# A change to a kernel

A Trainium2 kernel in Tile. Each change is traced through the code before it is run; then its result is given, and at the end why.

## The inputs

From the reference program:

~~~python
D_MODEL = 1024
BATCH = 1
SEQ = 1024
DEPTH = 1
DEC_BATCH = 8
DEC_SEQ = 1
PAST_LEN = 8192
PAGE_SIZE = 128
EXPAND = 2
D_INNER = EXPAND * D_MODEL
HEAD_DIM = 64
N_HEADS = D_INNER // HEAD_DIM
N_GROUPS = 8
HEADS_PER_GROUP = N_HEADS // N_GROUPS
D_STATE = 128
CONV_WIDTH = 4
CONV_DIM = D_INNER + 2 * N_GROUPS * D_STATE
CHUNK = 128
POOL_DIM = D_MODEL
POOL_WINDOWS = (2, 4, 8, 16)
N_POOL_GROUPS = len(POOL_WINDOWS)
POOL_GROUP_DIM = POOL_DIM // N_POOL_GROUPS
POOL_BUF = max(POOL_WINDOWS) - 1
D_FF = -(-8 * D_MODEL // (3 * 256)) * 256
IN_WIDTHS = (D_INNER, CONV_DIM, N_HEADS, POOL_DIM, D_MODEL, D_MODEL)
IN_DIM = sum(IN_WIDTHS)
EPS = 1e-6
kernel_name = 'hybrid_ssd_pool_gated_decoder_step'
_drawn_inputs = setup_inputs
def setup_inputs(seed: int = 0) -> dict:
    key = jax.random.key(seed)
    ks = jax.random.split(key, 24)
    f32 = jnp.float32
    nrm = lambda k, s, sc: jax.random.normal(k, s, f32) * sc
    gain = lambda k, n: 1.0 + nrm(k, (DEPTH, n), 0.05)
    dt0 = jnp.exp(jax.random.uniform(ks[10], (DEPTH, N_HEADS), f32, np.log(1e-3), np.log(1e-1)))
    return {
        'x_prompt': nrm(ks[0], (BATCH, SEQ, D_MODEL), 1.0),
        'x_sample': nrm(ks[1], (DEC_BATCH, DEC_SEQ, D_MODEL), 1.0),
        'state_conv': nrm(ks[2], (DEPTH, DEC_BATCH, CONV_WIDTH - 1, CONV_DIM), 1.0),
        'state_ssm': nrm(ks[3], (DEPTH, DEC_BATCH, N_HEADS, HEAD_DIM, D_STATE), 0.1),
        'state_pool': nrm(ks[4], (DEPTH, DEC_BATCH, POOL_BUF, POOL_DIM), 1.0),
        'norm_mix_pre': gain(ks[5], D_MODEL),
        'norm_mix_post': gain(ks[6], D_MODEL),
        'norm_ffn_pre': gain(ks[7], D_MODEL),
        'norm_ffn_post': gain(ks[8], D_MODEL),
        'w_in': nrm(ks[9], (DEPTH, D_MODEL, IN_DIM), D_MODEL ** -0.5),
        'conv_w': nrm(ks[11], (DEPTH, CONV_WIDTH, CONV_DIM), CONV_WIDTH ** -0.5),
        'conv_b': nrm(ks[12], (DEPTH, CONV_DIM), 0.01),
        'dt_bias': dt0 + jnp.log(-jnp.expm1(-dt0)),
        'a_log': jnp.log(jax.random.uniform(ks[13], (DEPTH, N_HEADS), f32, 1.0, 16.0)),
        'd_skip': 1.0 + nrm(ks[14], (DEPTH, N_HEADS), 0.1),
        'ssm_norm': gain(ks[15], D_INNER),
        'w_pool_group': nrm(ks[16], (DEPTH, N_POOL_GROUPS, POOL_GROUP_DIM, POOL_GROUP_DIM), POOL_GROUP_DIM ** -0.5),
        'pool_scale': 1.0 + nrm(ks[17], (DEPTH, POOL_DIM), 0.1),
        'w_branch_a': nrm(ks[18], (DEPTH, D_INNER, D_MODEL), D_INNER ** -0.5),
        'w_branch_b': nrm(ks[19], (DEPTH, POOL_DIM, D_MODEL), POOL_DIM ** -0.5),
        'w_out': nrm(ks[20], (DEPTH, D_MODEL, D_MODEL), D_MODEL ** -0.5),
        'w_ffn_in': nrm(ks[21], (DEPTH, D_MODEL, 2 * D_FF), D_MODEL ** -0.5),
        'w_ffn_out': nrm(ks[22], (DEPTH, D_FF, D_MODEL), D_FF ** -0.5),
    }
def setup_inputs(seed=0):
    import zlib
    import numpy as np
    out = dict(_drawn_inputs(seed))
    spreads = {}
    factors = {'conv_b': 3.791}
    for name, (base, spread) in spreads.items():
        noise = np.random.default_rng([zlib.crc32(name.encode()), seed]).standard_normal(out[name].shape)
        drawn = base * np.exp(spread * noise) if base else spread * noise
        out[name] = __import__('jax').numpy.asarray(drawn.astype(out[name].dtype))
    for name, factor in factors.items():
        out[name] = (out[name] * factor).astype(out[name].dtype)
    return out
~~~

## The kernel

This version passes the check below. Parts that the changes do not touch are left out, as marked.

~~~python
from contextlib import ExitStack
import concourse.bass as bass
import concourse.tile as tile
from concourse import mybir
from concourse.masks import make_identity
from concourse._compat import with_exitstack
F32 = mybir.dt.float32
F32R = mybir.dt.float32r
AF = mybir.ActivationFunctionType
ALU = mybir.AluOpType
AX = mybir.AxisListType
PSUM = bass.MemoryType.PSUM
DRAM = bass.MemoryType.DRAM
P = 128
SEQ = 1024
NS = 8
T = SEQ + NS
W = T // 3
KT = 8
TH = [slice(i * W, (i + 1) * W) for i in range(3)]
G = 8
# ... lines 22 to 24 left out
UW = 1060
CW = 1056
SOFF = 1027
# ... lines 28 to 30 left out
LTH = (slice(0, 384), slice(384, 768), slice(768, T))
LTOK = (0, 128, 136)
NR = 36
WOUT = [(tuple(range(8)), (4, 5, 6, 7)), ((7, 6, 5, 4, 0, 1, 2, 3), ())]
Q = T // 4
QS = [slice(i * Q, (i + 1) * Q) for i in range(4)]
TOKQ = (0, 128, 130)
FILL = 4
UNITS = [u for i in range(FILL, NFF) for u in [(i, (0, 1))] + [(i - FILL, (1,))] * (i < 2 * FILL)]
PRODS = (("pj", "B11"), ("Sy", "B21"), ("pj", "T2"), ("T", "T1"), ("Sy", "B22"), ("pj", "T3"), ("pj", "T4"))
AHEAD = 4
PN0 = (1, 2, 3, 4, 5, 6, 8, 8, 10, 11, 11, 11)
PN1 = (0, 1, 4, 6, 6, 8, 9, 11, 13, 14)
XE = ((0, 0, 1, 1, 0, 0, 1, 1), (0, 0, 1, 1, 1, 0, 1, 1))
XA = ((1, 1, 1, 1), (0, 1, 1, 1))
FFE = (0, 0, 0, 0, 0, 0, 0, 0)
WSQ = (0, 1, 0, 0)
# ... lines 48 to 53 stand in the diff
WZ, WX, WB, WC, WU, WGA, WGB = 0, 16, 32, 40, 48, 56, 64
def schedule(main, side, at, extra=(), run=None):
    for n, _ in enumerate(main):
        for i, m in enumerate(extra):
            if m == n:
                run(i)
        for _ in range(at.count(n)):
# ... lines 61 to 73 stand in the diff
@with_exitstack
def layer_kernel(ctx: ExitStack, tc: tile.TileContext, xT, wi, wdt, wpool, wba, wbb, wo, wfi,
                 wff, wfo, pp, rows, prevc, prevp, sssm,
                 yT, o_conv, o_ssmp, o_ssms, o_poolp, o_pools):
    nc = tc.nc
    sync, act, dve, pool, pe = nc.sync, nc.scalar, nc.vector, nc.gpsimd, nc.tensor
    const = ctx.enter_context(tc.tile_pool(name="const", bufs=1))
# ... lines 81 to 110 stand in the diff
        for i, (order, kept) in enumerate(WOUT):
            for ob in order:
                if i == 0 or ob not in WOUT[0][1]:
                    want(("wo", i, ob), wo[ob], eng=pool if i else dve, rows_=ob in kept)
        for j in range(FILL):
            for i in range(2):
                want(("ff", j, i), wfi[j, i], eng=dve if FFE[2 * j + i] else pool)
        for j, _ in UNITS:
            for i in range(2):
                want(("fr", j, i), wfi[j, i], raw="big" if i else "wr")
        for s in range(len(SLICES)):
            for i in range(2 if s == 0 else 4):
                want(("fo", s, i), wff[i] if s == 0 else wfo[s - 1, i], rows_=s == len(SLICES) - 1)
    stage = {"raw": [], "split": {}, "nd": 0, "ns": 0, "nu": 0}
    def w_dma():
        i = stage["nd"]
        if i < len(plan):
# ... lines 128 to 133 stand in the diff
            stage["raw"].append(raw)
            stage["nd"] += 1
    def w_split():
        i = stage["ns"]
        if i < len(plan) and plan[i][5] is None:
            _, _, n, eng, rows_, _ = plan[i]
            raw = stage["raw"].pop(0)
            if rows_:
                wh, wl = row(n, F32R, "wh"), row(n, F32R, "wl")
            else:
                wh = wp.tile([P, n], F32R, name="wh", tag="wh", bufs=2)
                wl = wp.tile([P, n], F32R, name="wl", tag="wl", bufs=2)
            act.copy(out=wh, in_=raw)
            eng.tensor_tensor(out=wl, in0=raw, in1=wh, op=ALU.subtract)
            stage["split"][i] = (wh, wl)
            stage["ns"] += 1
            w_dma()
    def load_w(*key):
        i = stage["nu"]
        assert plan[i][0] == key, (plan[i][0], key)
        if stage["ns"] <= i:
            w_split()
        stage["nu"] += 1
        w_split()
        return stage["split"].pop(i)
    def load_raw(*key):
        i = stage["nu"]
        assert plan[i][0] == key and stage["ns"] == i, (plan[i][0], key)
        stage["nu"] += 1
        stage["ns"] += 1
# ... lines 164 to 170 stand in the diff
    load_x(0)
    plan_weights()
    w_dma()
    w_dma()
    load_x(1)
    load_x(2)
    ppt = const.tile([P, NPP], F32, name="ppt")
    act.dma_start(out=ppt, in_=pp)
    rbc = const.tile([P, 64], F32, name="rbc")
    act.dma_start(out=rbc, in_=rows.unsqueeze(0).broadcast_to([P, 64]))
    eps1 = const.tile([P, 1], F32, name="eps1")
    dve.memset(eps1, EPS)
    root = const.tile([P, 1], F32, name="root")
    act.activation(out=root, in_=eps1, func=AF.Sqrt)
    eps4 = const.tile([P, 1], F32, name="eps4")
    dve.memset(eps4, 4 * EPS)
    ones = const.tile([P, P], F32, name="ones")
    dve.memset(ones, 1.0)
    ident = const.tile([P, P], F32, name="ident")
    make_identity(nc, ident)
    tri = const.tile([P, P], F32, name="tri")
# ... lines 192 to 196 left out
    hcw = const.tile([P, 160], F32, name="hcw")
# ... lines 198 to 201 left out
        pe.matmul(out, wh, xh, start=start, stop=False)
        pe.matmul(out, wh, xl, start=False, stop=False)
        return pe.matmul(out, wl, xh, start=False, stop=stop)
    def sum_cols(bk, src, toks=TOK, c0=0):
        for i, off in enumerate(toks):
            pe.matmul(bk[:, c0 + i:c0 + i + 1], src[:, off:off + P], ones[:, 0:1], start=True, stop=True)
    def rstd_diag(bk, scale, epst, n=3):
# ... lines 209 to 225 left out
        ob = bank("T")
# ... lines 227 to 234 left out
    xh = [None] * KT
    xl = [None] * KT
# ... lines 237 to 250 left out
    def in_scale(th, rB):
        los = []
        sl = TH[th]
# ... lines 254 to 266 left out
    def in_units(wts, th, mids=()):
# ... lines 268 to 276 left out
    def in_unit(wt, th):
        return in_units([wt], th)[0]
    def load_in(blk):
        return load_w("in", blk)
# ... lines 281 to 284 left out
    def pool_proj(gi, first=False):
        us = [row(UW, name="U") for _ in range(2)]
        for U in us:
            pool.memset(U[:, 0:16], 0.0)
        if first:
            sacc = in_squares(0)
            w_split()
            dgs = in_rstd(sacc)
        def evac(kb, th, pt):
            act.copy(out=us[kb][:, 16 + th * W:16 + (th + 1) * W], in_=pt)
        if first:
            nxt = [in_squares(1), None]
            fence = []
            rB = rstd_spread(dgs, fence=fence)
            with tc.issue_after(fence[0]):
                ws = [load_in(WU + 2 * gi)]
            hi = in_scale(0, rB)
            with tc.issue_after(hi):
                ws.append(load_in(WU + 2 * gi + 1))
            for th in range(3):
                if th == 0:
                    nxt[1] = in_squares(2)
                dg, fence = [], []
                pts = in_units(ws, th, {} if th == 2 else {MIDS[0]: lambda: dg.extend(in_rstd(nxt[th])),
                                                           MIDS[1]: lambda: in_scale(th + 1, rstd_spread(dg, fence=fence)),
                                                           MIDS[2]: lambda: dt_mm(th)})
                for kb in range(2):
                    evac(kb, th, pts[kb])
        else:
            ws = [load_in(WU + 2 * gi + kb) for kb in range(2)]
            for kb in range(2):
                for th in range(3):
                    evac(kb, th, in_unit(ws[kb], th))
        return us
    def pool_group(gi, us):
        w = 2 << gi
        ds = []
        for kb in range(2):
            blk = 2 * gi + kb
            U = us[kb]
            pv = const.tile([P, NS, 16], F32, name="pv", tag="pv", bufs=1)
# ... lines 326 to 342 left out
            ss = const.tile([P, NS], F32, name="ss", tag="ss", bufs=2)
            dve.reduce_sum(out=ss, in_=pv[:, :, 16 - w:16], axis=AX.X)
            dve.tensor_copy(out=a[:, 16 + SEQ:16 + T], in_=ss)
            d = pp2[i]
            dve.scalar_tensor_tensor(out=d[:, w - 1:T], in0=a[:, 16 + w - 1:16 + T], scalar=1.0 / w,
                                     in1=U[:, 16 + w - 1:16 + T], op0=ALU.mult, op1=ALU.subtract)
            dve.tensor_tensor(out=d[:, :w - 1], in0=a[:, 16:16 + w - 1], in1=icnt[:, :w - 1], op=ALU.mult)
            dve.tensor_tensor(out=d[:, :w - 1], in0=d[:, :w - 1], in1=U[:, 16:16 + w - 1], op=ALU.subtract)
            ds.append(d)
        return ds
    def pool_split(ds):
        dh, dl = [], []
        for d in ds:
            h = row(dt=F32R, name="dh")
            act.copy(out=h, in_=d[:, :T])
            l = row(dt=F32R, name="dl")
            dve.tensor_tensor(out=l, in0=d[:, :T], in1=h, op=ALU.subtract)
            dh.append(h)
            dl.append(l)
        return dh, dl
    def pool_mix(gi, dh, dl):
        wh, wl = load_w("pool", gi)
        for ob in range(2):
# ... lines 366 to 372 stand in the diff
                act.activation(out=yb[:, TH[th]], in_=pt[:, :W], func=AF.Copy, scale=pcol(PP_PSC, blk))
            sync.dma_start(out=s_yb[blk], in_=yb)
    dtT = const.tile([P, 9, 32], F32, name="dtT")
    wend = const.tile([P, 8, 32], F32, name="wend")
    acT = const.tile([P, 8, 32], F32, name="acT")
    cd = const.tile([P, 8, 32], F32, name="cd")
    dts = const.tile([P, 2, P], F32, name="dts")
    s_ac = dram.tile([8, 32, P], F32, name="s_ac")
    s_ea = dram.tile([8, 32, P], F32, name="s_ea")
    s_dt = dram.tile([2, 2, P], F32, name="s_dt")
    id4 = const.tile([P, 32], F32, name="id4")
    d4 = row(name="d4")
    wdr = row(256, name="wdr")
    def dt_setup():
        act.dma_start(out=wdr, in_=wdt.rearrange("p k c -> p (k c)"))
        dve.tensor_tensor(out=id4, in0=ident[:, 0:32], in1=ident[:, 32:64], op=ALU.add)
        for q4 in (64, 96):
            dve.tensor_tensor(out=id4, in0=id4, in1=ident[:, q4:q4 + 32], op=ALU.add)
    def dt_mm(th):
        pt = bank(("y", "S", "y")[th])
        for kk in range(2):
            for q4 in range(4):
                k = kk * 4 + q4
                pe.matmul(pt[q4 * 32:(q4 + 1) * 32, :W], wdr[:, k * 32:(k + 1) * 32], x_rows[k][:, TH[th]],
                          start=(kk == 0), stop=(kk == 1))
        return act.copy(out=d4[:, TH[th]], in_=pt[:, :W]).ins
    def dt_phase(cp):
        pd = bank("T")
        for c in range(9):
            cs = slice(c * P, (c + 1) * P) if c < 8 else slice(T - P, T)
            pe.matmul(pd[:, c * 32:(c + 1) * 32], d4[:, cs], id4, start=True, stop=True)
        x3 = row(288, name="dx")
        xv = x3.rearrange("p (c h) -> p c h", h=32)
        dve.tensor_tensor(out=xv, in0=pd[:, :288].rearrange("p (c h) -> p c h", h=32),
                          in1=rbc[:, 0:32].unsqueeze(1).broadcast_to([P, 9, 32]), op=ALU.add)
        e1 = row(288, name="e1")
        s = row(288, name="s1")
        dve.scalar_tensor_tensor(out=e1, in0=x3, scalar=-1.0, in1=x3, op0=ALU.mult, op1=ALU.max)
        act.activation(out=e1, in_=e1, func=AF.Exp, scale=-1.0)
        dve.tensor_scalar(out=s, in0=e1, scalar1=2.0, scalar2=None, op0=ALU.add)
        dve.reciprocal(out=s, in_=s)
        dve.tensor_tensor(out=s, in0=e1, in1=s, op=ALU.mult)
        q = row(288, name="q1")
        dve.tensor_tensor(out=q, in0=s, in1=s, op=ALU.mult)
        h = row(288, name="h1")
        dve.tensor_scalar(out=h, in0=q, scalar1=1.0 / 17, scalar2=None, op0=ALU.mult)
        for n in (15, 13, 11, 9, 7, 5, 3):
            dve.scalar_tensor_tensor(out=h, in0=h, scalar=1.0 / n, in1=q, op0=ALU.add, op1=ALU.mult)
        dve.scalar_tensor_tensor(out=h, in0=h, scalar=1.0, in1=s, op0=ALU.add, op1=ALU.mult)
        dve.tensor_scalar(out=x3, in0=x3, scalar1=0.0, scalar2=None, op0=ALU.max)
        dve.scalar_tensor_tensor(out=dtT.rearrange("p c h -> p (c h)"), in0=h, scalar=2.0, in1=x3,
                                 op0=ALU.mult, op1=ALU.add)
        an = const.tile([P, 32], F32, name="an")
        with tc.issue_after(cp):
            act.activation(out=an, in_=rbc[:, 32:64], func=AF.Exp)
        dve.tensor_scalar(out=an, in0=an, scalar1=-1.0, scalar2=None, op0=ALU.mult)
        return an
    def dt_phase2(an):
# ... lines 431 to 439 left out
        act.copy(out=acf, in_=b1[:, 0:256])
# ... lines 441 to 457 left out
        for q_ in range(2):
            dve.tensor_copy(out=dsc[:, q_], in_=dsd[:, q_])
        b4 = bank("T")
        for q_ in range(2):
            for r2 in range(2):
                i = q_ * 2 + r2
                pe.transpose(b4[:16, i * P:(i + 1) * P], dsc[:, q_, r2, :], ident)
        dr = row(32, name="dr")
        drv = dr[:16].rearrange("p (i b) -> p i b", i=4)
        dve.tensor_copy(out=drv, in_=b4[:16].rearrange("p (i t) -> p i t", i=4)[:, :, P - NS:])
        sync.dma_start(out=s_dt.rearrange("q r (h b) -> h (q r) b", b=NS), in_=drv)
# ... lines 469 to 491 stand in the diff
    ssacc = const.tile([P, T], F32, name="ssacc")
    rBs = ssacc
    srd = [None]
    def ssm_rms(th, step):
        if step == 0:
            bk = bank("T")
            sum_cols(bk, ssacc[:, TH[th]])
            srd[0] = rstd_diag(bk, 1.0 / 2048, eps4)
        else:
            act.copy(out=ssacc[:, TH[th]], in_=rstd_spread(srd[0]))
# ... lines 502 to 516 stand in the diff
                if th < 2:
                    act.copy(out=U[:, 3 + th * W:3 + (th + 1) * W], in_=pt)
                else:
                    act.copy(out=U[:, 3 + 2 * W:3 + SEQ], in_=pt[:, :W - NS])
                    act.copy(out=us[:, :, 3], in_=pt[:, W - NS:])
                if th < 2:
                    yield
            pool.tensor_copy(out=cs[:, j].rearrange("p (b k) -> p b k", k=3),
# ... lines 525 to 540 stand in the diff
        for j in range(2):
            wt = load_in(WZ + 2 * g + j)
            Z = row(name="Z")
            d[f"z{j}"] = Z
            for th in range(3):
                pt = in_unit(wt, th)
                act.activation(out=Z[:, TH[th]], in_=pt, func=AF.Tanh, scale=0.5)
                dve.scalar_tensor_tensor(out=Z[:, TH[th]], in0=Z[:, TH[th]], scalar=1.0, in1=pt,
                                         op0=ALU.add, op1=ALU.mult)
# ... lines 550 to 576 stand in the diff
        return S[:, SOFF:SOFF + 32].rearrange("p (b k) -> p b k", k=4)[:, :, 0]
    def ssd(g):
        d = grp[g]
        SB, SC, SX = d["B"], d["C"], (d["x0"], d["x1"])
        tb = bank("T")
        bcs = sp.tile([P, 2, NS], F32, name="bcs", tag="bcs", bufs=1)
        for i, S in enumerate((SB, SC)):
            pool.tensor_copy(out=bcs[:, i], in_=samples(S))
        pe.transpose(tb[:16, 0:P], bcs.rearrange("p a b -> p (a b)"), ident)
        bcr = sp.tile([16, P], F32, name="bcr", tag="bcr", bufs=1)
        act.copy(out=bcr, in_=tb[:16, 0:P])
        sync.dma_start(out=s_bc[g].rearrange("a (b n) -> (a b) n", n=P), in_=bcr)
        Y = [row(name="Y") for _ in range(2)]
        hs = slice(4 * g, 4 * g + 4)
        pend = [None, None]
        hst = [None]
        eA = [None]
        def stage1(c):
            cs = slice(c * P, (c + 1) * P)
            tb = bank("T")
# ... lines 597 to 611 left out
            for h in range(R):
                act.activation(out=E[:, h], in_=E[:, h], func=AF.Relu, scale=-1.0,
                               bias=acT[:, c, 4 * g + h:4 * g + h + 1])
# ... lines 615 to 659 left out
        dst = {}
        def v3(t):
            return t.rearrange("p (b n) -> p b n", n=P)
        def decode(a, step):
            hp = 2 * g + a
            if step == 0:
# ... lines 666 to 676 left out
                dst[a] = (st, tmp)
            elif step == 1:
                st, tmp = dst[a]
                dve.tensor_tensor(out=st, in0=st, in1=tmp, op=ALU.add)
                sync.dma_start(out=o_ssms[hp], in_=v3(st))
                pool.tensor_tensor(out=tmp, in0=st, in1=bc[1], op=ALU.mult)
            else:
                st, tmp = dst.pop(a)
                ys = sp.tile([P, NS], F32, name="ys", tag="ys", bufs=1)
                dve.reduce_sum(out=ys, in_=v3(tmp), axis=AX.X)
                dve.scalar_tensor_tensor(out=Y[a][:, SEQ:T], in0=samples(SX[a]), scalar=pcol(PP_D, hp), in1=ys,
                                         op0=ALU.mult, op1=ALU.add)
        st1 = {}
        for u in range(2 * NCH + 2):
            if u % 2 == 0 and u < 2 * NCH:
                st1[u // 2] = stage1(u // 2)
            if u >= 3 and u % 2 == 1:
                c = (u - 3) // 2
# ... lines 695 to 700 stand in the diff
        for a in range(2):
            blk = 2 * g + a
            dve.tensor_tensor(out=Y[a], in0=Y[a], in1=d[f"z{a}"], op=ALU.mult)
            sync.dma_start(out=s_y[blk], in_=Y[a])
            if blk == 0:
                act.activation(out=ssacc, in_=Y[a], func=AF.Square)
            else:
                q = row(name="q")
                act.activation(out=q, in_=Y[a], func=AF.Square)
                pool.tensor_tensor(out=ssacc, in0=ssacc, in1=q, op=ALU.add)
        d.clear()
        yield
    quarters = [("a", q) for q in range(4)] + [("b", q) for q in range(2)]
    qraw = {}
    def load_quarter(i):
        kind, q = quarters[i]
        src = s_y if kind == "a" else s_yb
        qraw[i] = []
        for j in range(4):
            r_ = row(name="qr")
            sync.dma_start(out=r_, in_=src[4 * q + j])
            qraw[i].append(r_)
        nxt_q[0] = ([], [])
    def split_quarter(i, j):
        kind, q = quarters[i]
        r_ = qraw[i][j]
        h = row(dt=F32R, name="qh")
        l = row(dt=F32R, name="ql")
        if kind == "b":
            act.copy(out=h, in_=r_)
            dve.tensor_tensor(out=l, in0=r_, in1=h, op=ALU.subtract)
        else:
            gain = pcol(PP_GSSM, 4 * q + j)
            act.activation(out=h, in_=r_, func=AF.Copy, scale=gain)
            dve.scalar_tensor_tensor(out=l, in0=r_, scalar=gain, in1=h, op0=ALU.mult, op1=ALU.subtract)
        nxt_q[0][0].append(h)
        nxt_q[0][1].append(l)
# ... lines 738 to 755 stand in the diff
        return lp.tile([P, n], dt, name=name, tag="big")
    m = [None] * KT
    mh = [None] * 8
    ml = [None] * 8
    def part(rows_, name, q4, k):
        i = q4 * 2 + k // 4
        if rows_[i] is None:
            rows_[i] = row(dt=F32R, name=name)
        return rows_[i][:, k % 4 * Q:k % 4 * Q + Q]
    for qi, (kind, q) in enumerate(quarters):
        qh, ql = nxt_q[0]
        for obp in range(4):
            wh, wl = load_w("br", qi, obp)
            if obp == 0 and qi + 1 < len(quarters):
                load_quarter(qi + 1)
            for o2 in range(2):
                ob = 2 * obp + o2
                if 3 <= ob <= 6 and qi + 1 < len(quarters):
# ... lines 774 to 779 stand in the diff
                        gt = big(n, "gl")
                        sync.dma_start(out=gt, in_=(s_ga if kind == "a" else s_gb)[ob][:, sl])
                    pt = bank("pj")[:, :n]
                    for k in range(4):
                        bs = slice(k * 256 + o2 * P, k * 256 + o2 * P + P)
                        mm3(pt, wh[:, bs], wl[:, bs], qh[k][:, sl], ql[k][:, sl], k == 0, k == 3)
                    if qi == 0:
                        act.copy(out=m[ob][:, sl], in_=pt)
                    elif kind == "a":
                        dve.tensor_tensor(out=m[ob][:, sl], in0=m[ob][:, sl], in1=pt, op=ALU.add)
                        if q == 3:
                            dve.scalar_tensor_tensor(out=gt, in0=gt, scalar=1.0, in1=rBs[:, sl],
                                                     op0=ALU.add, op1=ALU.mult)
                            dve.tensor_tensor(out=m[ob][:, sl], in0=m[ob][:, sl], in1=gt, op=ALU.mult)
                    else:
                        dve.scalar_tensor_tensor(out=gt, in0=gt, scalar=1.0, in1=pt,
                                                 op0=ALU.add, op1=ALU.mult)
                        dve.tensor_tensor(out=m[ob][:, sl], in0=m[ob][:, sl], in1=gt, op=ALU.add)
                        if q == 1:
                            hi, lo = part(mh, "mh", pi, ob), part(ml, "ml", pi, ob)
# ... lines 800 to 812 left out
    def load_xr(c):
        xr[c] = []
        for i in range(4):
            r_ = row(name="xr")
            sync.dma_start(out=r_.rearrange("p (o t) -> p o t", o=2), in_=xT[:, 2 * i:2 * i + 2, chunk(c)])
            xr[c].append(r_)
    def sq_add(src, sl, first, eng=pool):
# ... lines 820 to 832 left out
    def wout_pass(c):
        order, kept = WOUT[c]
        for i, ob in enumerate(order):
            wh, wl = keep.pop(ob) if ob in keep else load_w("wo", c, ob)
# ... lines 837 to 840 left out
            dst = mo[c][ob // 2][:, ob % 2 * H2:ob % 2 * H2 + H2]
            for p in range(2):
                pt = bank("pj")[:, :Q]
# ... lines 844 to 850 left out
    B = [{}, {}]
    def operand(c, name, k):
        if name in ("B11", "B12"):
            rs, o = B[c][name], k
        elif name in ("B22", "B21"):
            rs, o = B[c]["B2"][k // 2], k % 2 * 2 + (name == "B22")
        else:
            rs, o = B[c]["T"][k // 2 * 2 + (name in ("T2", "T4"))], k % 2 + 2 * (name in ("T3", "T4"))
        return tuple(r_[:, o * Q:(o + 1) * Q] for r_ in rs)
    def pair(name):
        return row(dt=F32R, name=name + "h"), row(dt=F32R, name=name + "l")
    def post_norm(c):
# ... lines 863 to 865 left out
        for i in range(4):
            r_ = mo[c][i]
# ... lines 868 to 882 left out
        B[c].update(B11=pair("b11"), B2=[pair("b2") for _ in range(2)], T=[pair("bt") for _ in range(4)])
# ... lines 884 to 889 left out
        def split(h, l, src, eng=dve):
            act.copy(out=h, in_=src)
            eng.tensor_tensor(out=l, in0=src, in1=h, op=ALU.subtract)
# ... lines 893 to 926 left out
    def fill_units():
        for j in range(FILL):
# ... lines 929 to 931 left out
            for i, (wh, wl) in enumerate(wgt):
                for p in range(2):
                    pt = bank("pj")[:, :Q]
# ... lines 935 to 947 left out
    def prep(u, pi):
# ... lines 949 to 951 left out
        g_, u_, s_ = sums[u]
        lo_, hi_ = slice(0, 512), slice(512, 1024)
        if pi == 0:
            src = g_[:, lo_]
        elif pi == 1:
            src = g_[:, hi_]
        elif pi == 2:
            dve.tensor_tensor(out=s_[:, lo_], in0=u_[:, lo_], in1=u_[:, hi_], op=ALU.add)
            src = s_[:, hi_]
            dve.tensor_tensor(out=src, in0=s_[:, lo_], in1=g_[:, lo_], op=ALU.subtract)
        elif pi == 3:
            src = s_[:, lo_]
        elif pi == 4:
            src = s_[:, hi_]
            dve.tensor_tensor(out=src, in0=g_[:, hi_], in1=src, op=ALU.subtract)
        elif pi == 5:
            src = s_[:, lo_]
            dve.tensor_tensor(out=src, in0=g_[:, lo_], in1=u_[:, lo_], op=ALU.subtract)
        else:
            src = u_[:, hi_]
# ... lines 972 to 975 left out
        else:
            n_ = ("wh", "wl")[t]
            w = wp.tile([P, 1024], F32R, name=n_, tag=n_, bufs=2)
        act.copy(out=w[:, lo_], in_=src)
        dve.tensor_tensor(out=w[:, hi_], in0=src, in1=w[:, lo_], op=ALU.subtract)
        ring.append(w)
    slots = [(u, pi) for u in range(len(UNITS)) for pi in range(7)]
    work = {}
    def product(i):
        u, pi = slots[i]
        j, cs = UNITS[u]
        tag, bname = PRODS[pi]
        w = ring.pop(0)
        for c in cs:
# ... lines 990 to 992 left out
            pt = bank("Sy"[c] if tag == "Sy" else tag)[:, :Q]
# ... lines 994 to 997 left out
            def add(dst, src, b_=pt):
# ... lines 999 to 1021 left out
    def load_act(k):
        raw = big(name="ar")
        sync.dma_start(out=raw, in_=s_act[k])
        h, l = pair("a")
        act.copy(out=h, in_=raw)
# ... lines 1027 to 1029 left out
    def ffn_out(s, ths=TH, last=False):
# ... lines 1031 to 1034 left out
        for wi_ in range(1024 // cw):
# ... lines 1036 to 1038 left out
            wh, wl = w_
            for o2 in range(cw // P):
# ... lines 1041 to 1045 left out
                for sl in ths:
                    n = sl.stop - sl.start
                    pt = bank("pj")[:, :n]
# ... lines 1049 to 1063 left out
    def finish(sl, toks):
        hr = []
        n = sl.stop - sl.start
        for i in range(0, KT, 2):
            r_ = row(2 * n, name="hr").rearrange("p (o t) -> p o t", o=2)
# ... lines 1069 to 1076 left out
        for ob in range(KT):
# ... lines 1078 to 1100 left out
        for _ in ffn_out(s):
# ... lines 1102 to 1105 left out
    side = None
    for sl, toks in zip(LTH, ((0, 128, 256), (0, 128, 256), LTOK)):
        interleave(ffn_out(s, (sl,), True), side, 1)
        side = finish(sl, toks)
    for _ in side:
# ... lines 1111 to 1126 left out
    main = np.concatenate([w_in[:, :6144], w_in[:, 6176:]], 1)
# ... lines 1128 to 1158 left out
    conv = np.concatenate([oc[:, :, 2:4].reshape(27, 2048), oc[:, :, 0].reshape(27, 1024),
                           oc[:, :, 1].reshape(27, 1024)], 1)
# ... lines 1161 to 1164 left out
    return tuple(c(v) for v in (y[None, :SEQ], y[SEQ:, None], conv[None, None, :3],
                                ssmp, poolp, conv[3:].reshape(1, NS, 3, 4096), ssms, pools))
# ... lines 1167 to 1178 left out
~~~

## The check

Each version is built for the chip and then run in the instruction-level simulator with its race detector on. The run must end, and the outputs must be finite and agree with the reference within bounds. A version can fail by a data race, a semaphore race, a deadlock, NaN or inf, wrong values, a read of memory that it has not written, or a refusal by the build. The simulator fills memory that was never written with NaN and refuses most reads of bytes that still belong to an earlier tile. Tile gives a tile its slot at its first write; tiles of one tag take their slots in the order in which the code first writes them, while other ready work may be reordered; a deadlock over slots is found when the kernel is built.

## Change 1, to the kernel above

~~~diff
--- before.py
+++ after.py
@@ -48,6 +48,14 @@
 MIDS = (4, 6, 7)
 PREP = (13, 13, 13)
 TPOOL = (((0,), ()), ((), (0, 1)))
+H = T // 2
+ZS = (0, 1, 2, 3, 4, 5, 6, 7)
+GREG = 2
+PAIRS = ("ga0 u2 x0 z0 ga1 u3 x1 z1 ga2 x2 z2 ga3 x3 z3 gb0 x4 z4 gb1 x5 z5 gb2 x6 z6 x7 z7").split()
+PAIRS = [p for p in PAIRS if p[0] != "z" or int(p[1:]) in ZS]
+MIXES = {0: 1, 4: 2, 8: 3}
+RING = 3
+PROD1 = ("B11", "T2", "B21", "T3", "T1", "T4", "B22")
 PP_G1, PP_GPOST, PP_GFFN, PP_GFPOST = 0, 8, 16, 24
 PP_GSSM, PP_PSC, PP_CB, PP_CW, PP_D = 32, 48, 56, 88, 216
 NPP = 232
@@ -61,13 +69,12 @@
             next(side, None)
     for _ in side:
         pass
-def interleave(main, side, every):
-    n = 0
+def interleave(main, side, steps):
     for _ in main:
-        n += 1
-        if side is not None and n % every == 0:
+        for _ in range(steps if side is not None else 0):
             if next(side, StopIteration) is StopIteration:
                 side = None
+                break
     if side is not None:
         for _ in side:
             pass
@@ -81,30 +88,39 @@
     rp = ctx.enter_context(tc.tile_pool(name="rp", bufs=NR))
     wp = ctx.enter_context(tc.tile_pool(name="wp", bufs=2))
     dram = ctx.enter_context(tc.tile_pool(name="scr", bufs=1, space=DRAM))
-    ps = ctx.enter_context(tc.tile_pool(name="ps", bufs=2, space=PSUM))
+    ps_ctx = ExitStack()
+    ps = [ps_ctx.enter_context(tc.tile_pool(name="ps", bufs=2, space=PSUM))]
+    xp_ctx = ExitStack()
+    xp = xp_ctx.enter_context(tc.tile_pool(name="xp", bufs=4))
     def row(n=T, dt=F32, name="row"):
         return rp.tile([P, n], dt, name=name, tag="R")
     def bank(tag):
-        return ps.tile([P, 512], F32, name=tag, tag=tag, bufs={"pj": 4, "T": 2, "S": 1, "y": 1}[tag])
+        return ps[0].tile([P, 512], F32, name=tag, tag=tag, bufs={"pj": 4, "T": 2, "S": 1, "y": 1}[tag])
+    def dbank():
+        return ps[0].tile([P, 1024], F32, name="dj", tag="dj", bufs=3)
     plan = []
+    def pair_base(name):
+        kind = name.rstrip("0123456789")
+        return {"ga": WGA, "gb": WGB, "u": WU, "x": WX, "z": WZ}[kind] + 2 * int(name[len(kind):])
     def want(key, src, n=1024, eng=dve, rows_=False, raw=None):
         plan.append((key, src if len(src.shape) == 2 else src.rearrange("p k c -> p (k c)"), n, eng, rows_, raw))
     def plan_weights():
-        def u_blocks(gi):
-            for kb in range(2):
-                want(("in", WU + 2 * gi + kb), wi[WU + 2 * gi + kb], eng=pool if 2 * gi + kb == 1 else dve)
-        u_blocks(0)
-        for gi in range(3):
-            u_blocks(gi + 1)
-            want(("pool", gi), wpool[gi], 512)
+        for blk in range(4):
+            want(("in", WU + blk), wi[WU + blk], eng=pool if blk == 1 else dve)
+        want(("pool", 0), wpool[0], 512)
+        for n, name in enumerate(PAIRS):
+            for i in range(2):
+                want(("pr", name, i), wi[pair_base(name) + i], raw="xp" if i else "wr")
+            if n - 1 in MIXES:
+                want(("pool", MIXES[n - 1]), wpool[MIXES[n - 1]], 512)
         for g in range(G):
-            for i, blk in enumerate((WB + g, WC + g, WX + 2 * g, WX + 2 * g + 1, WZ + 2 * g, WZ + 2 * g + 1)):
+            for blk in (WB + g, WC + g):
                 want(("in", blk), wi[blk])
-                if g == 0 and i == 2:
-                    want(("pool", 3), wpool[3], 512)
-        for base in (WGA, WGB):
-            for ob in range(KT):
-                want(("in", base + ob), wi[base + ob])
+            if g not in ZS:
+                for i in range(2):
+                    want(("in", WZ + 2 * g + i), wi[WZ + 2 * g + i])
+        for ob in range(KT - GREG, KT):
+            want(("in", WGB + ob), wi[WGB + ob])
         for qi in range(6):
             for obp in range(4):
                 want(("br", qi, obp), wba[qi, obp] if qi < 4 else wbb[qi - 4, obp], eng=pool if qi == 0 else dve)
@@ -128,6 +144,8 @@
             _, src, n, _, _, kind = plan[i]
             if kind == "big":
                 raw = big(n, "wu")
+            elif kind == "xp":
+                raw = xp.tile([P, T], F32, name="wu", tag="x")[:, :n]
             else:
                 raw = wp.tile([P, n], F32, name="wr", tag="wr", bufs=2)
             sync.dma_start(out=raw, in_=src)
@@ -164,7 +182,7 @@
         raw = stage["raw"].pop(0)
         w_dma()
         return raw
-    x_rows = [row(name="xrow") for _ in range(KT)]
+    x_rows = [xp.tile([P, T], F32, name="xrow", tag="x") if k < 4 else row(name="xrow") for k in range(KT)]
     def load_x(th):
         for k in range(KT):
             sync.dma_start(out=x_rows[k][:, TH[th]], in_=xT[:, k, TH[th]])
@@ -366,7 +384,7 @@
             blk = 2 * gi + ob
             yb = row(name="yb")
             for th in range(3):
-                pt = bank("pj")
+                pt = dbank() if gi else bank("pj")
                 for k in range(2):
                     bs = slice(k * 256 + ob * P, k * 256 + ob * P + P)
                     mm3(pt[:, :W], wh[:, bs], wl[:, bs], dh[k][:, TH[th]], dl[k][:, TH[th]], k == 0, k == 1)
@@ -469,23 +487,214 @@
         for r2 in range(2):
             sync.dma_start(out=dts[r2 * 64:(r2 + 1) * 64],
                            in_=s_dt[:, r2, :].unsqueeze(0).broadcast_to([64, 2, P]))
+    s_b12 = dram.tile([2, 4, P, H], F32, name="s_b12")
+    lo_, hi_ = slice(0, H), slice(H, T)
+    t2 = []
+    t43 = []
+    def t_sums():
+        for k in range(4):
+            eng = pool if k % 2 else dve
+            a, b, c, d = (x_rows[i][:, sl] for i in (k, 4 + k) for sl in (lo_, hi_))
+            eng.tensor_tensor(out=d, in0=d, in1=b, op=ALU.subtract)
+            eng.tensor_tensor(out=b, in0=b, in1=a, op=ALU.subtract)
+            eng.tensor_tensor(out=a, in0=a, in1=d, op=ALU.add)
+            eng.tensor_tensor(out=c, in0=c, in1=a, op=ALU.subtract)
+    def t_split():
+        for k in range(4):
+            if k % 2 == 0:
+                t2.append((row(dt=F32R, name="t2h"), row(dt=F32R, name="t2l")))
+            h, l = (r_[:, k % 2 * H:k % 2 * H + H] for r_ in t2[k // 2])
+            act.copy(out=h, in_=x_rows[k][:, lo_])
+            dve.tensor_tensor(out=l, in0=x_rows[k][:, lo_], in1=h, op=ALU.subtract)
+        for k in range(4):
+            h, l = row(dt=F32R, name="t43h"), row(dt=F32R, name="t43l")
+            act.copy(out=h, in_=x_rows[4 + k])
+            dve.tensor_tensor(out=l, in0=x_rows[4 + k], in1=h, op=ALU.subtract)
+            t43.append((h, l))
+    def t1_split():
+        for k in range(4):
+            for i, r_ in enumerate((xh[k], xl[k])):
+                sync.dma_start(out=s_b12[i, k], in_=r_[:, hi_].bitcast(F32))
+        for k in range(4):
+            act.copy(out=xh[k][:, hi_], in_=x_rows[k][:, hi_])
+            dve.tensor_tensor(out=xl[k][:, hi_], in0=x_rows[k][:, hi_], in1=xh[k][:, hi_], op=ALU.subtract)
+    def restore():
+        for k in range(4):
+            for i, r_ in enumerate((xh[k], xl[k])):
+                sync.dma_start(out=r_[:, hi_].bitcast(F32), in_=s_b12[i, k])
+        t2.clear()
+        t43.clear()
+    def operand1(name, k):
+        if name == "T2":
+            return tuple(r_[:, k % 2 * H:k % 2 * H + H] for r_ in t2[k // 2])
+        if name in ("T3", "T4"):
+            return tuple(r_[:, hi_ if name == "T3" else lo_] for r_ in t43[k])
+        i = k if name in ("B11", "T1") else 4 + k
+        return tuple(r_[:, hi_ if name in ("T1", "B22") else lo_] for r_ in (xh[i], xl[i]))
+    s_x = dram.tile([16, P, CW], F32, name="s_x")
+    s_z = dram.tile([16, P, T], F32, name="s_z")
+    s_ga = dram.tile([KT, P, T], F32, name="s_ga")
+    s_gb = dram.tile([KT, P, T], F32, name="s_gb")
+    ring1 = []
+    raw1 = {}
+    def prep1(i):
+        name, pi = PAIRS[i // 7], i % 7
+        a_, b_ = slice(0, 512), slice(512, 1024)
+        if pi == 0:
+            g_, u_ = load_raw("pr", name, 0), load_raw("pr", name, 1)
+            s_ = xp.tile([P, T], F32, name="ws", tag="x")
+            raw1[name] = (g_, u_, s_)
+            pool.tensor_tensor(out=s_[:, a_], in0=u_[:, a_], in1=u_[:, b_], op=ALU.add)
+            pool.tensor_tensor(out=s_[:, b_], in0=s_[:, a_], in1=g_[:, a_], op=ALU.subtract)
+        g_, u_, s_ = raw1[name]
+        s_ = s_[:, :1024]
+        if pi == 1:
+            pool.tensor_tensor(out=u_[:, a_], in0=g_[:, a_], in1=u_[:, a_], op=ALU.subtract)
+        elif pi == 2:
+            pool.tensor_tensor(out=s_[:, b_], in0=g_[:, b_], in1=s_[:, b_], op=ALU.subtract)
+        elif pi == 6:
+            del raw1[name]
+        src = (g_[:, a_], s_[:, b_], g_[:, b_], u_[:, a_], s_[:, a_], u_[:, b_], s_[:, b_])[pi]
+        n_ = ("wh", "wl")[i % 2]
+        w = wp.tile([P, 1024], F32R, name=n_, tag=n_, bufs=2)
+        act.copy(out=w[:, a_], in_=src)
+        dve.tensor_tensor(out=w[:, b_], in0=src, in1=w[:, a_], op=ALU.subtract)
+        ring1.append(w)
+    def two_(ap):
+        return ap.rearrange("p (b c) -> p b c", b=2)
+    def pair_rows(name):
+        if name[0] in "ux":
+            o = 16 if name[0] == "u" else 3
+            rs = [row(UW, name="U") for _ in range(2)]
+            for r_ in rs:
+                pool.memset(r_[:, 0:o], 0.0)
+        else:
+            o = 0
+            rs = [row(name="Z" if name[0] == "z" else "gt") for _ in range(2)]
+        return rs, [r_[:, o + t * H:o + t * H + H] for r_ in rs for t in range(2)]
+    pair = {}
+    def product1(i):
+        name, pi = PAIRS[i // 7], i % 7
+        if pi == 0:
+            pair["rows"], pair["q"] = pair_rows(name)
+        q11, q12, q21, q22 = (two_(q_) for q_ in pair["q"])
+        w = ring1.pop(0)
+        if pi in (0, 1, 3, 4):
+            pair[pi] = dbank()
+        pt = pair[{2: 0, 5: 3, 6: 4}.get(pi, pi)]
+        first = pi in (0, 1, 3, 4)
+        for b_ in range(2):
+            cs = slice(b_ * Q, b_ * Q + Q)
+            o = pt[:, b_ * 512:b_ * 512 + Q]
+            for k in range(4):
+                h, l = operand1(PROD1[pi], k)
+                wh_, wl_ = w[:, k * P:(k + 1) * P], w[:, 512 + k * P:512 + (k + 1) * P]
+                pe.matmul(o, wh_, h[:, cs], start=first and k == 0, stop=False, skip_group_check=True)
+                pe.matmul(o, wh_, l[:, cs], start=False, stop=False, skip_group_check=True)
+                pe.matmul(o, wl_, h[:, cs], start=False, stop=k == 3, skip_group_check=True)
+        v = pt.rearrange("p (b c) -> p b c", b=2)[:, :, :Q]
+        if pi == 0:
+            act.copy(out=q22, in_=v)
+        elif pi == 1:
+            dve.tensor_tensor(out=q12, in0=q22, in1=v, op=ALU.add)
+        elif pi == 2:
+            act.copy(out=q11, in_=v)
+        elif pi == 3:
+            dve.tensor_tensor(out=q22, in0=q12, in1=v, op=ALU.add)
+        elif pi == 4:
+            dve.tensor_tensor(out=q22, in0=q22, in1=v, op=ALU.add)
+        elif pi == 5:
+            dve.tensor_tensor(out=q21, in0=q12, in1=v, op=ALU.add)
+        else:
+            dve.tensor_tensor(out=q12, in0=q12, in1=v, op=ALU.add)
+    def conv(U, S, cb):
+        def tap(k):
+            i = 32 + cb * 4 + k
+            return hcw[:, i:i + 1]
+        act.activation(out=S[:, :CW], in_=U[:, 0:CW], func=AF.Identity, scale=tap(0), bias=hcw[:, cb:cb + 1])
+        for k in range(1, 4):
+            dve.scalar_tensor_tensor(out=S[:, :CW], in0=U[:, k:k + CW], scalar=tap(k), in1=S[:, :CW], op0=ALU.mult, op1=ALU.add)
+        act.activation(out=U[:, 0:CW], in_=S[:, :CW], func=AF.Tanh)
+        dve.scalar_tensor_tensor(out=S[:, :CW], in0=U[:, 0:CW], scalar=1.0, in1=S[:, :CW], op0=ALU.add, op1=ALU.mult)
+    def spots(U):
+        return U[:, SOFF:SOFF + 32].rearrange("p (b k) -> p b k", k=4)
+    def finish_pair(name, rs):
+        kind = name.rstrip("0123456789")
+        n = int(name[len(kind):])
+        if kind == "u":
+            pend.append((n, pool_split(pool_group(n, rs))))
+        elif kind == "x":
+            pv_ = const.tile([P, 2, NS, 3], F32, name="pvx", tag="pvx", bufs=1)
+            sync.dma_start(out=pv_, in_=prevc[n][:, 2:4])
+            cs_ = const.tile([P, 2, 27], F32, name="csx", tag="csx", bufs=1)
+            nw = const.tile([P, 2, NS], F32, name="nwx", tag="nwx", bufs=1)
+            for j in (1, 0):
+                U = rs[j]
+                pool.tensor_copy(out=nw[:, j], in_=U[:, 3 + SEQ:3 + T])
+                pool.tensor_copy(out=spots(U)[:, :, 0:3], in_=pv_[:, j])
+                pool.tensor_copy(out=spots(U)[:, :, 3], in_=nw[:, j])
+                pool.tensor_copy(out=cs_[:, j].rearrange("p (b k) -> p b k", k=3),
+                                 in_=U[:, SEQ - 1:SEQ + 35].rearrange("p (b k) -> p b k", k=4)[:, :, 1:4])
+                S = row(UW, name="S")
+                conv(U, S, 2 * n + j)
+                sync.dma_start(out=s_x[2 * n + j], in_=S[:, :CW])
+                yield
+            sync.dma_start(out=o_conv[n][:, 2:4], in_=cs_)
+        elif kind == "z":
+            for j in (1, 0):
+                t = row(name="tz")
+                act.activation(out=t, in_=rs[j], func=AF.Tanh, scale=0.5)
+                dve.scalar_tensor_tensor(out=rs[j], in0=t, scalar=1.0, in1=rs[j], op0=ALU.add, op1=ALU.mult)
+                sync.dma_start(out=s_z[2 * n + j], in_=rs[j])
+                yield
+        else:
+            for j in (1, 0):
+                act.activation(out=rs[j], in_=rs[j], func=AF.Tanh, scale=0.5)
+                sync.dma_start(out=(s_ga if kind == "ga" else s_gb)[2 * n + j], in_=rs[j])
+                yield
     dt_setup()
     us = pool_proj(0, True)
-    pend = pool_split(pool_group(0, us))
-    an = dt_phase(dt_mm(2))
-    us = pool_proj(1)
-    pool_mix(0, *pend)
-    pend = pool_split(pool_group(1, us))
-    dt_phase2(an)
-    us = pool_proj(2)
-    pool_mix(1, *pend)
-    pend = pool_split(pool_group(2, us))
-    us = pool_proj(3)
-    pool_mix(2, *pend)
-    last_mix = pool_group(3, us)
+    cp = dt_mm(2)
+    t_sums()
+    t_split()
+    us1 = pool_proj(1)
+    t1_split()
+    pool_mix(0, *pool_split(pool_group(0, us)))
+    an = dt_phase(cp)
+    ps_ctx.close()
+    ps_ctx = ExitStack()
+    ps[0] = ps_ctx.enter_context(tc.tile_pool(name="ps1", bufs=2, space=PSUM))
+    x_rows.clear()
+    pend = [(1, pool_split(pool_group(1, us1)))]
+    n_slots = 7 * len(PAIRS)
+    for i in range(RING):
+        prep1(i)
+    tail = iter(())
+    for i in range(n_slots):
+        if i + RING < n_slots:
+            prep1(i + RING)
+        product1(i)
+        next(tail, None)
+        if i % 7 == 6:
+            n = i // 7
+            for _ in tail:
+                pass
+            tail = finish_pair(PAIRS[n], pair["rows"])
+            if n == 1:
+                dt_phase2(an)
+            if n in MIXES:
+                gi, hl = pend.pop(0)
+                assert gi == MIXES[n]
+                pool_mix(gi, *hl)
+    for _ in tail:
+        pass
+    pair.clear()
+    xp_ctx.close()
+    ps_ctx.close()
+    ps_ctx = ctx.enter_context(ExitStack())
+    ps[0] = ps_ctx.enter_context(tc.tile_pool(name="ps2", bufs=2, space=PSUM))
+    restore()
     s_y = dram.tile([16, P, T], F32, name="s_y")
-    s_ga = dram.tile([KT, P, T], F32, name="s_ga")
-    s_gb = dram.tile([KT, P, T], F32, name="s_gb")
     s_bc = dram.tile([G, 2, NS * P], F32, name="s_bc")
     ssd_ctx = ExitStack()
     sp = ssd_ctx.enter_context(tc.tile_pool(name="sp", bufs=2))
@@ -502,15 +711,14 @@
     grp = [dict() for _ in range(G)]
     def conv_proj(g):
         d = grp[g]
-        pvc = sp.tile([P, 4, NS, 3], F32, name="pvc", tag="pvc", bufs=1)
-        sync.dma_start(out=pvc, in_=prevc[g])
-        cs = sp.tile([P, 4, 27], F32, name="cs", tag="cs", bufs=1)
-        for j, (key, blk, cb) in enumerate((("B", WB + g, 16 + g), ("C", WC + g, 24 + g),
-                                            ("x0", WX + 2 * g, 2 * g), ("x1", WX + 2 * g + 1, 2 * g + 1))):
+        pvc = sp.tile([P, 2, NS, 3], F32, name="pvc", tag="pvc", bufs=1)
+        sync.dma_start(out=pvc, in_=prevc[g][:, 0:2])
+        cs = sp.tile([P, 2, 27], F32, name="cs", tag="cs", bufs=1)
+        for j, (key, blk, cb) in enumerate((("B", WB + g, 16 + g), ("C", WC + g, 24 + g))):
             wt = load_in(blk)
             U = row(UW, name="U")
             pool.memset(U[:, 0:3], 0.0)
-            us = U[:, SOFF:SOFF + 32].rearrange("p (b k) -> p b k", k=4)
+            us = spots(U)
             pool.tensor_copy(out=us[:, :, 0:3], in_=pvc[:, j])
             for th in range(3):
                 pt = in_unit(wt, th)
@@ -525,16 +733,12 @@
                              in_=U[:, SEQ - 1:SEQ + 35].rearrange("p (b k) -> p b k", k=4)[:, :, 1:4])
             S = row(UW, name="S")
             d[key] = S
-            def tap(k):
-                i = 32 + cb * 4 + k
-                return hcw[:, i:i + 1]
-            act.activation(out=S[:, :CW], in_=U[:, 0:CW], func=AF.Identity, scale=tap(0), bias=hcw[:, cb:cb + 1])
-            for k in range(1, 4):
-                dve.scalar_tensor_tensor(out=S[:, :CW], in0=U[:, k:k + CW], scalar=tap(k), in1=S[:, :CW], op0=ALU.mult, op1=ALU.add)
-            act.activation(out=U[:, 0:CW], in_=S[:, :CW], func=AF.Tanh)
-            dve.scalar_tensor_tensor(out=S[:, :CW], in0=U[:, 0:CW], scalar=1.0, in1=S[:, :CW], op0=ALU.add, op1=ALU.mult)
-            if j == 3:
-                sync.dma_start(out=o_conv[g], in_=cs)
+            conv(U, S, cb)
+            if j == 1:
+                sync.dma_start(out=o_conv[g][:, 0:2], in_=cs)
+                for i in range(2):
+                    d[f"x{i}"] = row(UW, name="SX")
+                    sync.dma_start(out=d[f"x{i}"][:, :CW], in_=s_x[2 * g + i])
             yield
     def z_proj(g):
         d = grp[g]
@@ -550,27 +754,17 @@
                 yield
     def group_proj(g):
         yield from conv_proj(g)
-        yield from z_proj(g)
+        if g not in ZS:
+            yield from z_proj(g)
     def gates():
-        n = 0
-        for base, dst in ((WGA, s_ga), (WGB, s_gb)):
-            for ob in range(KT):
-                wt = load_in(base + ob)
-                gt = row(name="gt")
-                for th in range(3):
-                    pt = in_unit(wt, th)
-                    act.activation(out=gt[:, TH[th]], in_=pt, func=AF.Tanh, scale=0.5)
-                    n += 1
-                    if n in (24, 27, 30):
-                        ssm_rms(n // 3 - 8, 0)
-                    elif n in (26, 29, 32):
-                        ssm_rms((n - 26) // 3, 1)
-                    elif n == 34:
-                        load_quarter(0)
-                    elif n in (38, 40, 42, 44):
-                        split_quarter(0, (n - 38) // 2)
-                    yield
-                sync.dma_start(out=dst[ob], in_=gt)
+        for ob in range(KT - GREG, KT):
+            wt = load_in(WGB + ob)
+            gt = row(name="gt")
+            for th in range(3):
+                pt = in_unit(wt, th)
+                act.activation(out=gt[:, TH[th]], in_=pt, func=AF.Tanh, scale=0.5)
+                yield
+            sync.dma_start(out=s_gb[ob], in_=gt)
     def b4x(ap, n):
         return ap.unsqueeze(2).broadcast_to([P, ap.shape[1], n])
     def samples(S):
@@ -695,6 +889,10 @@
                 stage2(c, *st1.pop(c))
             if u in (4, 6, 8, 10, 12, 14):
                 decode(int(u >= 10), (u - 4) // 2 % 3)
+            if u == 15 and g in ZS:
+                for a in range(2):
+                    d[f"z{a}"] = row(name="Z")
+                    sync.dma_start(out=d[f"z{a}"], in_=s_z[2 * g + a])
             if u < 2 * NCH + 1:
                 yield
         sync.dma_start(out=o_ssmp[g], in_=hst[0].rearrange("p r q -> p (r q)"))
@@ -738,18 +936,14 @@
         if j == 3:
             del qraw[i]
     nxt_q = [None]
-    def first():
-        it = group_proj(0)
-        for i, _ in enumerate(it):
-            if i == 3:
-                pend = pool_split(last_mix)
-            elif i == 6:
-                pool_mix(3, *pend)
-            yield
-    interleave(first(), None, 1)
+    for _ in group_proj(0):
+        pass
     for g in range(1, G):
-        interleave(group_proj(g), ssd(g - 1), 1)
-    interleave(gates(), ssd(G - 1), 1)
+        interleave(group_proj(g), ssd(g - 1), 3 if g - 1 in ZS else 2)
+    interleave(gates(), ssd(G - 1), 3)
+    load_quarter(0)
+    for j in range(4):
+        split_quarter(0, j)
     ssd_ctx.close()
     lp = ctx.enter_context(tc.tile_pool(name="lp", bufs=4))
     def big(n=T, name="big", dt=F32):
@@ -774,6 +968,8 @@
                     split_quarter(qi + 1, ob - 3)
                 if qi == 0:
                     m[ob] = row(name="m")
+                if qi == 1 and 1 <= ob <= 6:
+                    ssm_rms((ob - 1) // 2, (ob - 1) % 2)
                 for pi, sl in enumerate(TH if qi < 5 else QS):
                     n = sl.stop - sl.start
                     if qi >= 3:
~~~

### Trace

1. Hunks in order.
- Constants: `H = 516`, `ZS` = all groups, `GREG = 2`, 24 `PAIRS`, `MIXES`, `RING = 3`, `PROD1`.
- `interleave`: `steps` side trips per main trip.
- Pools: PSUM pool behind `ps[0]`, new SBUF pool `xp` (tag "x", 4 slots of [128,1032] fp32), `dbank` (tag "dj", 2 banks, 3 slots); plan rewritten with raw "pr" entries.
- `w_dma`: kind "xp" takes a tag "x" tile.
- `x_rows[0:4]` move to `xp`.
- `pool_mix`: `dbank()` for `gi` > 0.
- Main block: `t_sums`, `t_split`, `t1_split`, `restore`, `prep1`, `product1`, `finish_pair`; DRAM `s_b12`, `s_x`, `s_z`; pools ps, ps1, ps2 in turn.
- `conv_proj`: B and C only, x reloaded from `s_x`.
- `group_proj`, `gates`: no z, two gb blocks.
- `ssd`: z reloaded at `u == 15`.
- Tail: new interleave steps, quarter 0 loaded after the SSD.
- `ssm_rms` moved into `qi == 1`.

2. Can the pools be closed in this order? Opening order: const, rp, wp, scr, ps, xp. The first `ps_ctx.close()` comes while `xp` is open, then ps1 opens; later `xp_ctx.close()` precedes the close of ps1. The pools are in different memories, and `xp` is the last SBUF pool opened when it closes. Whether the builder demands one stack across memories, the Trainium skill does not say; no finding rests on it.

3. Plan order against load order. Plan: u0..u3, pool0, ga0 0/1, u2 0/1, pool1, x0 0/1. `pool1` follows pair n = 1 since `n - 1 in MIXES`. `prep1(7m)` is issued at i = 7m − 3: pair 1 at i = 4, `pool_mix(1)` at i = 6, pair 2 at i = 11. The order agrees. For n = 4: pair 5 at i = 32, pool2 at i = 34. For n = 8: pair 9 at i = 60, pool3 at i = 62. `load_w("pool", 0)` ends in a `w_split` that skips raw entries, so `ns == nu == 5` at the first `load_raw`. At i = 4, `ns` reaches 9; `load_w` at i = 6 splits entry 9 itself. The assertions hold.

4. Does `pend` hold the right group? `finish_pair` is a generator. u2 is n = 1; its body runs at `next(tail)` for i = 14, before the pop at i = 34. u3 is n = 5, run at i = 42, popped at i = 62. `gi == MIXES[n]` each time.

5. Slots of tag "x". `w_dma` runs two entries ahead: entry 5 (ga0,0, "wr") is issued when u3 is split, entry 6 ("xp") when pool0 is split at the end of `load_w(u3)`, inside `pool_proj(1)`. It needs one `x_rows[k]` released, which happens after `t1_split`, written later. Does `t1_split` wait behind it? Its `s_b12` stores wait on earlier writes of `xh`/`xl`; its copies wait on `pool_proj(1)` matmuls, whose weights are already loaded. Tile may reorder ready work past a DMA lacking a slot, so the cycle is open. Steady state: `u_` and `s_` of pair n, then `u_` of n+1 prefetched, `s_` of n+1 at i = 7n+4, and `u_` of n+2 issued just before it. Pair n's last reads are `prep1` pi 5 and 6 at i = 7n+2, 7n+3, which come earlier in program order and free the slots.

6. Tag "wr" (2 slots), i = 4: `g_` of ga0 is last read at pi 2, `g_` of u2 is live, pool1 raw follows. Pool1's raw is held until i = 6; x0's `g_` DMA waits for it or for u2's `g_` (pi 2, i = 6). Both come free.

7. Tags "wh"/"wl" (2 slots each) with `pool_mix` inside the ring. At i = 6, `w7` (wl), `w8` (wh), `w9` (wl) are prepared and unconsumed. `load_w("pool", 1)` then takes a wh (free: `w6` is consumed) and a wl. Both wl slots hold `w7` and `w9`. In program order `pool_mix` precedes `product1(7)`. The pool `wl` gets a slot when `product1(7)` ends, so product 7 must overtake the `pool_mix` matmuls. Can it?

8. Tag "dj", 3 slots, first written in code order. Pair 0 took `pair[0]`, `[1]`, `[3]`, `[4]`, all released by i = 6. `pool_mix(1)` then takes six dbanks, and `product1(7)` (pi = 0) takes the seventh: `pair[pi] = dbank()`. Its first write must follow the first writes of all six. Each `mm3` writes first with `wh, xh`, but its third matmul needs `wl`. Three tiles get slots and a first write; none is evacuated without `wl`; the fourth waits for a slot; product 7's dbank waits behind it; `w7` is never released. `w9` belongs to pi 2, which adds into product 7's `pair[0]`, so it is held as well. The cycle closes, provided pool `wl` is first written after `w9`.

9. Checking that provision. At i = 6, `prep1(9)` is issued before `pool_mix`. Could pool1 have been split earlier? Up to that point `w_split` is called only from `load_w` and `pool_proj(first)`; the printed tail of `load_raw` is `pop`, `w_dma()`, `return`, and lines 162-163 only bump counters. So the split comes at i = 6, after `w9`. `w7`: 7 % 2 = 1, wl; `w9`: wl. Both carry `bufs=2`, as does `w_split`'s wl. The provision holds, and the deadlock does not depend on timing. Even if the scheduler ran `w7`'s preparation late, same-tag order puts `w7`, `w9` before pool `wl`.

10. Faults met earlier in the trace? PSUM ps1: dj 6 banks plus "T" 2 for `dt_phase2` is 8; part of `dt_phase2` is left out. Matmul outputs are 258 columns at offsets 0 and 512, one bank each. `pair = {}` is later rebound by `def pair`, after its use. `product1` reads one PSUM input per DVE instruction; GpSimd touches SBUF only. SBUF: `xp` adds 16.5 KB, about what `lp` (4 slots) takes later; the total cannot be formed.

11. Arithmetic. With P1 = A11·B11, U2 = P1 + S2·T2 goes to q12; q22 = U2 + S3·(B22−B12) + S1·T1; q21 = U2 + P7 + A22·(B21 − T2); q12 = U2 + P5 + (A12 − S2)·B22. `d` = B22−B12, `b` = T1, `a` = B11+B22−B12, `c` = B21−a. The Winograd identities match. Whether `x_rows` hold the scaled input lies in `in_scale`, left out.

12. Uninitialised reads: U columns 1059 stay unwritten, `conv` reads up to 3+1056 = 1059 exclusive; columns 1027..1058 are filled by `spots` after `nw` saves 1027..1034. Closed.

13. Weighing. The slot cycle of steps 7 to 9 (pool `wl` → `w7` → seventh dj tile → `pool_mix` banks → pool `wl`) is certain on every schedule that keeps tag order and is found at the build. A space or pool-order refusal is only possible. The forecast is a deadlock.

Verdict before the run: it deadlocks (chance of passing: 22 in 100).

### Result

The version deadlocked.

~~~text
DeadlockException: Deadlock detected!
Tile pvx_2831 (needed by I-2832, InstDMACopy from kernel.py::628) is waiting for a slot of tag 'pvx' (without tag= or offset=, a tile's tag is its name) of pool 'const' (bufs=1); all of that tag's slots are held by pvx_1836.
Tile pv_1598 (needed by I-1599, InstDMACopy from kernel.py::344) is waiting for a slot of tag 'pv' (without tag= or offset=, a tile's tag is its name) of pool 'const' (bufs=1); all of that tag's slots are held by pv_1579.
Tile ws_1420 (needed by I-1421, InstTensorTensor from kernel.py::547) is waiting for a slot of tag 'x' of pool 'xp' (bufs=4); all of that tag's slots are held by ws_1145, wu_1008, wu_1239, wu_1418.
Tile wh_1293 (needed by I-1294, InstTensorCopy from kernel.py::560) is waiting for a slot of tag 'wh' (without tag= or offset=, a tile's tag is its name) of pool 'wp' (bufs=2); all of that tag's slots are held by wh_1178, wh_1235.
Tile wl_1236 (needed by I-1238, InstTensorTensor from kernel.py::165) is waiting for a slot of tag 'wl' (without tag= or offset=, a tile's tag is its name) of pool 'wp' (bufs=2); all of that tag's slots are held by wl_1148, wl_1207.
Tile dj_1268 (needed by I-1269, InstMatmult from kernel.py::220) is waiting for a slot of tag 'dj' (without tag= or offset=, a tile's tag is its name) of pool 'ps1' (bufs=3); all of that tag's slots are held by dj_1242, dj_1250, dj_1258.
Tile wr_1416 (needed by I-1417, InstDMACopy from kernel.py::151) is waiting for a slot of tag 'wr' (without tag= or offset=, a tile's tag is its name) of pool 'wp' (bufs=2); all of that tag's slots are held by wr_1141, wr_1143.
If the tiles on a line above must be live at the same time, raise bufs= for their tag or give some of them another tag.
  line 1371, in kernel: with tile.TileContext(nc) as tc:
~~~

## Trying a fix

Steps 7 to 9 found it: `wl_1236` is pool 1's low half, `wl_1148` and `wl_1207` are w7 and w9, `dj_1268` the fourth mix bank. A mix needs one free slot per half; preparing w9 after it supplies that without more SBUF.

~~~diff
--- before.py
+++ after.py
@@ -672,5 +672,6 @@
     tail = iter(())
     for i in range(n_slots):
-        if i + RING < n_slots:
+        late = i % 7 == 6 and i // 7 in MIXES
+        if not late and i + RING < n_slots:
             prep1(i + RING)
         product1(i)
@@ -687,4 +688,5 @@
                 assert gi == MIXES[n]
                 pool_mix(gi, *hl)
+                prep1(i + RING)
     for _ in tail:
         pass
~~~

At each mix only w(i+1) and w(i+2) are live, one `wh` and one `wl`, so both pool halves find slots and the six banks drain before product i+1. The plan order holds, because the delayed preparation is pi 2 and loads nothing; the last one is 65 of 168. Rows run close to 36 in the x pairs, and the later phases were never reached, so a hidden slot, value or race fault remains the main risk. Chance of passing: 66 in 100.

The patched version passed the check.

The patched version passed, so this order of mixes and preparations has no deadlock; it was not run on a chip. The patch cures the fault and gives up one preparation of lead at each of the three mixes. One number is false: the forecast says "65 of 168", but 25 pairs make 175 slots. Its row count in the x pairs rests partly on left-out lines of `pool_group`.

## Why change 1 failed

The deciding rule comes from the check: tiles of one tag are first written in code order, so a later tile cannot pass a blocked earlier one. In the earlier kernel, `load_w` ran one split ahead, and the held tiles were read by matmuls written before those of the waiting weight.

On a chip. The build stops while the instructions are being ordered, so no program exists and nothing reaches a chip.

The trace in hindsight. Steps 7 to 9 decided it.

Two steps are false:
- Step 1 says "24 `PAIRS`". The count is 25: 4 ga, 3 gb, 2 u, 8 x, 8 z.
- Step 6 says "Both come free". Pool1's raw tile is read by the subtract that writes the blocked `wl`, so it stays held; it is likely wr_1141, one of the two holders that block wr_1416.

The release that step 5 counts on does not come for pair 1 in this version either. The last read of its `u_` is in w12, which waits behind w10 for a `wh`, and that of its `s_` is in w13, which waits behind the pool `wl`; hence the wait on tag "x" in the message.

The pool-order doubt of step 2 and the space doubts of step 10 are settled: the patched version keeps the same pools and builds. Step 10 rested on left-out lines of `dt_phase2`, step 11 on those of `in_scale`; the passing run supports both in the simulator.

To carry over. When a prefetch ring shares pool tags with another loader that is called in mid-loop, count the tiles of each tag that are prepared but unconsumed at that call. Then check whether the consumer that would free a slot must itself wait for the blocked work, by its data or by a tile of another tag that is first written after it.
